# A change to a kernel

A Trainium2 kernel in Tile. Each change is traced through the code before it is run; then its result is given, and at the end why.

## The inputs

From the reference program:

~~~python
D_MODEL = 1024
BATCH = 1
SEQ = 256
DEPTH = 1
HEAD_DIM = 64
CONV_WIDTH = D_MODEL // 4
RET_WIDTH = D_MODEL // 4
ATT_WIDTH = D_MODEL // 2
MIX_WIDTH = CONV_WIDTH + RET_WIDTH + ATT_WIDTH
RET_HEADS = RET_WIDTH // HEAD_DIM
ATT_HEADS = ATT_WIDTH // HEAD_DIM
CONV_K = 31
RET_CHUNK = 128
MOBA_BLOCK = 256
MOBA_TOPK = 3
Q_CHUNK = 32
RMS_EPS = 1e-6
LN_EPS = 1e-5
NEG = -1e30
IN_SIZES = (CONV_WIDTH, CONV_WIDTH, CONV_WIDTH,
            RET_WIDTH, RET_WIDTH, RET_WIDTH, RET_WIDTH,
            ATT_WIDTH, ATT_WIDTH, ATT_WIDTH, ATT_WIDTH)
IN_WIDTH = sum(IN_SIZES)
SPLIT_POINTS = tuple(int(s) for s in np.cumsum(IN_SIZES)[:-1])
kernel_name = "hymba_conv_retention_moba_hybrid"
_drawn_inputs = setup_inputs
def setup_inputs(seed: int = 0) -> dict:
    key = jax.random.key(seed)
    ks = jax.random.split(key, 12)
    f32 = jnp.float32
    x = jax.random.normal(ks[0], (BATCH, SEQ, D_MODEL), f32)
    norm_g = 1.0 + 0.05 * jax.random.normal(ks[1], (DEPTH, D_MODEL), f32)
    w_in = jax.random.normal(ks[2], (DEPTH, D_MODEL, IN_WIDTH), f32) * D_MODEL ** -0.5
    conv_w = jax.random.normal(ks[3], (DEPTH, CONV_K, CONV_WIDTH), f32) * CONV_K ** -0.5
    conv_b = 0.02 * jax.random.normal(ks[4], (DEPTH, CONV_WIDTH), f32)
    conv_ln_g = 1.0 + 0.05 * jax.random.normal(ks[5], (DEPTH, CONV_WIDTH), f32)
    conv_ln_b = 0.02 * jax.random.normal(ks[6], (DEPTH, CONV_WIDTH), f32)
    conv_pw_w = jax.random.normal(ks[7], (DEPTH, CONV_WIDTH, CONV_WIDTH), f32) * CONV_WIDTH ** -0.5
    conv_pw_b = 0.02 * jax.random.normal(ks[8], (DEPTH, CONV_WIDTH), f32)
    w_out = jax.random.normal(ks[9], (DEPTH, MIX_WIDTH, D_MODEL), f32) * MIX_WIDTH ** -0.5
    final_g = 1.0 + 0.05 * jax.random.normal(ks[10], (D_MODEL,), f32)
    return {"x": x, "norm_g": norm_g, "w_in": w_in, "conv_w": conv_w, "conv_b": conv_b,
            "conv_ln_g": conv_ln_g, "conv_ln_b": conv_ln_b, "conv_pw_w": conv_pw_w,
            "conv_pw_b": conv_pw_b, "w_out": w_out, "final_g": final_g}
def setup_inputs(seed=0):
    import zlib
    import numpy as np
    out = dict(_drawn_inputs(seed))
    spreads = {}
    factors = {'conv_b': 8.0, 'conv_ln_g': 5.448, 'conv_ln_b': 8.0, 'conv_pw_b': 8.0}
    for name, (base, spread) in spreads.items():
        noise = np.random.default_rng([zlib.crc32(name.encode()), seed]).standard_normal(out[name].shape)
        drawn = base * np.exp(spread * noise) if base else spread * noise
        out[name] = __import__('jax').numpy.asarray(drawn.astype(out[name].dtype))
    for name, factor in factors.items():
        out[name] = (out[name] * factor).astype(out[name].dtype)
    return out
~~~

## The kernel

This version passes the check below.

~~~python
from contextlib import ExitStack
import numpy as np
import concourse.bass as bass
import concourse.tile as tile
from concourse import mybir
from concourse.masks import make_identity
from concourse._compat import with_exitstack
F32 = mybir.dt.float32
BF16 = mybir.dt.bfloat16
F32R = mybir.dt.float32r
AF = mybir.ActivationFunctionType
ALU = mybir.AluOpType
PSUM = bass.MemoryType.PSUM
P = 128
SEQ = 256
D = 1024
KC = D // P
HD = 64
TAPS = 31
RET_HEADS = 4
ATT_HEADS = 8
GW = 512
WARM = 8
RAW, PARTS = 7, 8
SPLIT_AHEAD, LOAD_AHEAD = 4, 6
ON_DVE = set(range(10))
FILL = {1: 4, 2: 5, 3: 3, 4: 4, 5: 4, 6: 4, 7: 4, 8: 4, 9: 5, 10: 4, 11: 4, 12: 4, 13: 4, 14: 4, 15: 5}
A_VAL, A_GLU, A_GATE, R_Q, R_K, R_V, R_GATE, M_Q, M_K, M_V, M_GATE = (
    0, 256, 512, 768, 1024, 1280, 1536, 1792, 2304, 2816, 3328)
ROW_GROUP = [(M_V, 512), (R_V, 256), (R_GATE, 256)]
SLOTS = [A_VAL, A_GLU, A_VAL + P, A_GLU + P, A_GATE, A_GATE + P,
         M_GATE, M_GATE + P, M_GATE + 2 * P, M_GATE + 3 * P, R_Q, R_K, R_Q + P, R_K + P,
         M_Q, M_K, M_Q + P, M_K + P, M_Q + 2 * P, M_K + 2 * P, M_Q + 3 * P, M_K + 3 * P]
NS = len(SLOTS)
POINT = 21
CH = 32
@with_exitstack
def hybrid(ctx: ExitStack, tc: tile.TileContext, xt, xn, wi, wo, taps, pw, fg, dec, dist, out):
    nc = tc.nc
    const = ctx.enter_context(tc.tile_pool(name="const", bufs=1))
    rawp = ctx.enter_context(tc.tile_pool(name="rawp", bufs=RAW))
    hlp = ctx.enter_context(tc.tile_pool(name="hlp", bufs=PARTS))
    work = ctx.enter_context(tc.tile_pool(name="work", bufs=2))
    psum = ctx.enter_context(tc.tile_pool(name="psum", bufs=7, space=PSUM))
    accp = ctx.enter_context(tc.tile_pool(name="accp", bufs=1, space=PSUM))
    ctx.enter_context(tc.manual_schedule())
    def bank(name):
        return psum.tile([P, 512], F32, name=name, tag="ps")
    w_of = lambda n: nc.const_aps.tensor(1.0, [P, n], BF16)
    p_warm = bank("p_warm")
    for _ in range(WARM):
        nc.tensor.matmul(p_warm, w_of(P), w_of(512), start=True, stop=True)
    tiny = const.tile([P, 2], F32, name="tiny")
    nc.gpsimd.memset(tiny, 0.0)
    nc.scalar.activation(tiny[:, 1:2], tiny[:, 0:1], AF.Silu)
    mhalf = const.tile([P, 8], F32, name="mhalf")
    nc.gpsimd.memset(mhalf, -0.5)
    ident = const.tile([P, P], F32, name="ident")
    make_identity(nc, ident)
    u = const.tile([P, 2, TAPS - 1 + SEQ], F32, name="u")
    nc.gpsimd.memset(u[:, :, :TAPS - 1], 0.0)
    units = []
    for k in range(KC):
        for i in range(2 if k < 2 else 1):
            n = GW if k < 2 else 2 * GW
            units.append((wi, k * 2 * GW + i * GW, n, f"g{k}_{i}"))
    ROWS = len(units)
    at_slot = {}
    for n in range(NS):
        if n == POINT:
            PW = len(units)
            units.append((pw, 0, 512, "pw"))
        at_slot[n] = len(units)
        units.append((wi, 2 * KC * GW + n * KC * P, KC * P, f"s{n}"))
    WO = len(units)
    units += [(wo, h * KC * GW + 2 * i * GW, 2 * GW, f"o{h}_{i}") for i in range(4) for h in range(2)]
    raws, parts = {}, {}
    def load(j):
        src, off, n, name = units[j]
        raws[j] = rawp.tile([P, 1024], F32, name="raw_" + name, tag="raw")[:, :n]
        nc.sync.dma_start(out=raws[j], in_=src[:, off:off + n])
    def high(j):
        n, name = units[j][2:]
        hi = hlp.tile([P, 1024], F32R, name="hi_" + name, tag="hi")[:, :n]
        lo = hlp.tile([P, 1024], F32R, name="lo_" + name, tag="lo")[:, :n]
        nc.scalar.copy(out=hi, in_=raws[j])
        parts[j] = hi, lo
    def low(j):
        hi, lo = parts[j]
        eng = nc.vector if j in ON_DVE else nc.gpsimd
        eng.tensor_tensor(out=lo, in0=raws.pop(j), in1=hi.bitcast(F32), op=ALU.subtract)
    at = {"load": 0, "split": 0}
    def ahead(j):
        while at["load"] < min(len(units), j + LOAD_AHEAD + 1) or at["split"] < min(len(units), j + SPLIT_AHEAD + 1):
            if at["split"] < min(at["load"], j + SPLIT_AHEAD + 1) and at["load"] - at["split"] >= RAW - 1 or \
                    at["load"] >= min(len(units), j + LOAD_AHEAD + 1):
                high(at["split"])
                low(at["split"])
                at["split"] += 1
            else:
                load(at["load"])
                extra.get(at["load"], lambda: None)()
                at["load"] += 1
    xt_sb = const.tile([P, CH + KC * SEQ], F32, name="xt_sb", tag="xt_dec")
    xh = const.tile([P, KC, SEQ], F32R, name="xh")
    xl = const.tile([P, KC, SEQ], F32R, name="xl")
    xn_sb = const.tile([P, 2, D], F32, name="xn_sb")
    ch = const.tile([P, CH], F32, name="ch")
    cb = [ch[:, 8 + c:9 + c] for c in range(2)]
    lng = [ch[:, 10 + c:11 + c] for c in range(2)]
    lnb = [ch[:, 12 + c:13 + c] for c in range(2)]
    pwb = [ch[:, 14 + c:15 + c] for c in range(2)]
    tp = const.tile([P, 2, TAPS], F32, name="tp")
    dec_sb = const.tile([P, RET_HEADS, 384], F32, name="dec_sb", tag="xt_dec")
    dist_sb = const.tile([P, 384], F32, name="dist_sb")
    fg_sb = const.tile([P, D], F32, name="fg_sb")
    def load_x(k):
        a, b = (0 if k == 0 else CH + k * SEQ), CH + (k + 1) * SEQ
        nc.sync.dma_start(out=xt_sb[:, a:b], in_=xt[:, a:b])
    def load_fg():
        nc.sync.dma_start(out=fg_sb, in_=bass.AP(tensor=fg.tensor, offset=fg.offset, ap=[[0, P], [1, D]]))
    extra = {ROWS + 2: lambda: nc.sync.dma_start(out=tp, in_=taps),
             ROWS + 8: lambda: nc.sync.dma_start(out=dec_sb, in_=dec),
             ROWS + 10: lambda: nc.sync.dma_start(out=dist_sb, in_=dist),
             WO + 7: load_fg}
    def x_chunk(k):
        src, g = xt_sb[:, CH + k * SEQ:CH + (k + 1) * SEQ], xt_sb[:, k:k + 1]
        if k == 0:
            nc.vector.tensor_scalar(xh[:, k], src, g, None, op0=ALU.mult)
        else:
            nc.scalar.activation(xh[:, k], src, AF.Copy, scale=g)
        nc.vector.scalar_tensor_tensor(xl[:, k], src, g, xh[:, k].bitcast(F32), op0=ALU.mult, op1=ALU.subtract)
    def rsqrt(dst, src, n, mul, add):
        t = work.tile([P, 8], F32, name="rs_t", tag="rs_t")[:, :n]
        nc.vector.tensor_scalar(t, src, mul, add, op0=ALU.mult, op1=ALU.add)
        nc.gpsimd.tensor_tensor(out=dst, in0=t, in1=mhalf[:, :n], op=ALU.pow)
    ss = const.tile([P, 2], F32, name="ss")
    rstd = const.tile([P, 2], F32, name="rstd")
    rb_sb = const.tile([P, SEQ], F32, name="rb_sb")
    def square(b):
        junk = work.tile([P, D], BF16, name="junk", tag="junk", bufs=1)
        nc.scalar.activation(junk, xn_sb[:, b], AF.Square, accum_out=ss[:, b:b + 1])
    def mm3(p, lh, ll, rh, rl, first, last):
        nc.tensor.matmul(p, lh, rh, start=first, stop=False)
        nc.tensor.matmul(p, ll, rh, start=False, stop=False)
        return nc.tensor.matmul(p, lh, rl, start=False, stop=last)
    pv = [bank(f"p_rows{b}") for b in range(4)]
    def rows(k, pieces):
        for w, part in ((0, 0), (0, 1), (1, 0)):
            for i, hi, lo in pieces:
                for b in range(2):
                    s = slice(b * P, (b + 1) * P)
                    nc.tensor.matmul(pv[2 * i + b], (xl if part else xh)[:, k, s], lo if w else hi,
                                     start=(k == 0 and w == 0 and part == 0), stop=(k == KC - 1 and w == 1))
    j = 0
    load_x(0)
    for k in range(KC):
        mine = [j, j + 1] if k < 2 else [j]
        for m in mine:
            load(m)
        if k < KC - 1:
            load_x(k + 1)
        if k in (3, 5):
            nc.sync.dma_start(out=xn_sb[:, k // 4], in_=xn[:, k // 4])
        high(mine[0])
        x_chunk(k)
        low(mine[0])
        for m in mine[1:]:
            high(m)
            low(m)
        if k in (5, 6):
            square(k - 5)
        if k == 6:
            rsqrt(rstd, ss, 2, 1.0 / D, 1e-6)
        if k < 2:
            for i, m in enumerate(mine):
                rows(k, [(i, *parts.pop(m))])
        else:
            hi, lo = parts.pop(j)
            rows(k, [(i, hi[:, i * GW:(i + 1) * GW], lo[:, i * GW:(i + 1) * GW]) for i in range(2)])
        j += len(mine)
    nc.vector.tensor_copy(out=ch, in_=xt_sb[:, :CH])
    at["load"] = at["split"] = ROWS
    ahead(ROWS - 1)
    rb = bank("p_rb")
    for b in range(2):
        nc.tensor.matmul(rb[:, b * P:(b + 1) * P], rstd[:, b:b + 1].to_broadcast([P, P]), ident, start=True, stop=True)
    nc.scalar.copy(out=rb_sb, in_=rb[:, :SEQ])
    mv = const.tile([P, 2, 512], F32, name="mv")
    rv = const.tile([P, 2, 256], F32, name="rv")
    rgate = const.tile([P, 2, 256], F32, name="rgate")
    for b in range(2):
        nc.scalar.activation(mv[:, b], pv[b], AF.Copy, scale=rstd[:, b:b + 1])
    for b in range(2):
        nc.scalar.activation(rgate[:, b], pv[2 + b][:, 256:], AF.Silu, scale=rstd[:, b:b + 1])
        nc.scalar.activation(rv[:, b], pv[2 + b][:, :256], AF.Copy, scale=rstd[:, b:b + 1])
    def cols(n, between):
        hi, lo = parts.pop(at_slot[n])
        p = bank(f"p_s{n}")[:, :SEQ]
        for k in range(KC):
            s = slice(k * P, (k + 1) * P)
            nc.tensor.matmul(p, hi[:, s], xh[:, k], start=(k == 0), stop=False)
            nc.tensor.matmul(p, hi[:, s], xl[:, k], start=False, stop=False)
        for f in between:
            f()
        for k in range(KC):
            s = slice(k * P, (k + 1) * P)
            nc.tensor.matmul(p, lo[:, s], xh[:, k], start=False, stop=(k == KC - 1))
        return p
    def scaled(dst, p):
        nc.vector.tensor_tensor(out=dst, in0=p, in1=rb_sb, op=ALU.mult)
    yh = const.tile([P, KC, SEQ], F32R, name="yh")
    yl = const.tile([P, KC, SEQ], F32R, name="yl")
    def put_y(c, src):
        nc.scalar.copy(out=yh[:, c], in_=src)
        nc.vector.tensor_tensor(out=yl[:, c], in0=src, in1=yh[:, c].bitcast(F32), op=ALU.subtract)
    gates = const.tile([P, 6, SEQ], F32, name="gates")
    sh = const.tile([P, 2, SEQ], F32R, name="sh")
    sll = const.tile([P, 2, SEQ], F32R, name="sll")
    acc = const.tile([P, 2, SEQ], F32, name="acc")
    sums = accp.tile([P, 2, SEQ], F32, name="sums")
    todo = []
    def glu(c, val, gl):
        sg = work.tile([P, SEQ], F32, name="sg", tag="sg", bufs=1)
        scaled(sg, gl)
        nc.scalar.activation(sg, sg, AF.Sigmoid)
        scaled(val, val)
        nc.vector.tensor_tensor(out=u[:, c, TAPS - 1:], in0=val, in1=sg, op=ALU.mult)
        todo.extend((c, t) for t in range(TAPS))
    def fill(n):
        for c, t in todo[:n]:
            w = tp[:, c, t:t + 1]
            if t == 0:
                nc.vector.tensor_scalar(sums[:, c], u[:, c, :SEQ], w, cb[c], op0=ALU.mult, op1=ALU.add)
            else:
                to = acc if t == TAPS - 1 else sums
                nc.vector.scalar_tensor_tensor(to[:, c], u[:, c, t:t + SEQ], w, sums[:, c],
                                               op0=ALU.mult, op1=ALU.add)
        del todo[:n]
    yn = const.tile([P, 2, 256], F32, name="yn", tag="yn_ro")
    def conv_norm():
        for b in range(2):
            p = bank(f"p_ln{b}")
            for c in range(2):
                nc.tensor.transpose(p[:, c * P:(c + 1) * P], acc[:, c, b * P:(b + 1) * P], ident)
            s6 = work.tile([P, 6], F32, name="ln_s", tag="ln_s")
            mvv = work.tile([P, 2], F32, name="ln_mv", tag="ln_mv")
            rs = work.tile([P, 1], F32, name="ln_r", tag="ln_r")
            nc.vector.bn_stats(out=s6, in_=p[:, :256])
            nc.vector.bn_aggr(out=mvv, in_=s6)
            rsqrt(rs, mvv[:, 1:2], 1, 1.0, 1e-5)
            norms.append((b, p, mvv, rs))
    norms = []
    def conv_back():
        for b, p, mvv, rs in norms:
            nc.vector.tensor_scalar(yn[:, b], p[:, :256], mvv[:, 0:1], rs, op0=ALU.subtract, op1=ALU.mult)
        for c in range(2):
            p = bank(f"p_z{c}")[:, :SEQ]
            for b in range(2):
                nc.tensor.transpose(p[:, b * P:(b + 1) * P], yn[:, b, c * P:(c + 1) * P], ident)
            nc.scalar.activation(sh[:, c], p, AF.Silu, bias=lnb[c], scale=lng[c])
            nc.scalar.activation(p, p, AF.Silu, bias=lnb[c], scale=lng[c])
            nc.vector.tensor_tensor(out=sll[:, c], in0=p, in1=sh[:, c].bitcast(F32), op=ALU.subtract)
    def conv_point():
        pwh, pwl = parts.pop(PW)
        for c in range(2):
            p = bank(f"p_pw{c}")[:, :SEQ]
            for k in range(2):
                s = slice(k * 256 + c * P, k * 256 + (c + 1) * P)
                mm3(p, pwh[:, s], pwl[:, s], sh[:, k], sll[:, k], k == 0, k == 1)
            nc.vector.scalar_tensor_tensor(p, p, pwb[c], gates[:, 4 + c], op0=ALU.add, op1=ALU.mult)
            put_y(c, p)
    rq, rk, st = {}, {}, {}
    def heads(p, name):
        t = work.tile([P, SEQ], F32, name=name, tag=name)
        scaled(t, p)
        return t
    def ret_scores(c):
        ps = [bank(f"p_st{2 * c + a}") for a in range(2)]
        for lhs, rhs, o, n in ((slice(0, P), slice(0, SEQ), 0, 256), (slice(P, SEQ), slice(P, SEQ), 256, P)):
            for a in range(2):
                r = slice(HD * a, HD * (a + 1))
                nc.tensor.matmul(ps[a][:, o:o + n], rk[c][r, lhs], rq[c][r, rhs], start=True, stop=True)
        for a in range(2):
            h = 2 * c + a
            st[h] = work.tile([P, 384], F32, name=f"st{h}", tag="st", bufs=4)
            nc.vector.tensor_tensor(out=st[h], in0=ps[a][:, :384], in1=dec_sb[:, h], op=ALU.mult)
    yr = const.tile([P, 2, 256], F32, name="yr")
    ro = {}
    def ret_values():
        ro[0] = const.tile([P, 2, SEQ], F32, name="ro", tag="yn_ro")
        for c in range(2):
            p = bank(f"p_rot{c}")
            for part in range(2):
                for h in (2 * c, 2 * c + 1):
                    r = slice(HD * (h % 2), HD * (h % 2) + HD)
                    hs = slice(h * HD, (h + 1) * HD)
                    if part == 0:
                        nc.tensor.matmul(p[r, :SEQ], rv[:, 0, hs], st[h][:, :SEQ], start=True, stop=False)
                    else:
                        nc.tensor.matmul(p[r, P:SEQ], rv[:, 1, hs], st[h][:, SEQ:], start=False, stop=True)
            nc.scalar.copy(out=ro[0][:, c], in_=p[:, :SEQ])
    rets = []
    def ret_norm():
        for b in range(2):
            p = bank(f"p_ro{b}")
            for c in range(2):
                nc.tensor.transpose(p[:, c * P:(c + 1) * P], ro[0][:, c, b * P:(b + 1) * P], ident)
            mv_ = work.tile([P, RET_HEADS, 2], F32, name="gn_mv", tag="gn_mv")
            for h in range(RET_HEADS):
                hs = slice(h * HD, (h + 1) * HD)
                s6 = work.tile([P, 6], F32, name="gn_s", tag="gn_s", bufs=4)
                nc.vector.bn_stats(out=s6, in_=p[:, hs])
                nc.vector.bn_aggr(out=mv_[:, h], in_=s6)
            rs = work.tile([P, RET_HEADS], F32, name="gn_r", tag="gn_r")
            rsqrt(rs, mv_[:, :, 1], RET_HEADS, 1.0, 1e-5)
            g3 = rgate[:, b].rearrange("p (h d) -> p h d", d=HD)
            nc.gpsimd.tensor_tensor(out=g3, in0=g3, in1=rs[:, :, None].to_broadcast([P, RET_HEADS, HD]), op=ALU.mult)
            p3 = p[:, :256].rearrange("p (h d) -> p h d", d=HD)
            nc.vector.tensor_tensor(out=p3, in0=p3, in1=mv_[:, :, 0:1].to_broadcast([P, RET_HEADS, HD]),
                                    op=ALU.subtract)
            rets.append(p)
    def ret_back():
        for b, p in enumerate(rets):
            nc.vector.tensor_tensor(out=yr[:, b], in0=p[:, :256], in1=rgate[:, b], op=ALU.mult)
        for c in range(2):
            p = bank(f"p_yr{c}")[:, :SEQ]
            for b in range(2):
                nc.tensor.transpose(p[:, b * P:(b + 1) * P], yr[:, b, c * P:(c + 1) * P], ident)
            put_y(2 + c, p)
    mq, mk, pt, pr, sms, bias = {}, {}, {}, {}, {}, {}
    def alibi(hp):
        for h in (2 * hp, 2 * hp + 1):
            bias[h] = work.tile([P, 384], F32, name=f"bias{h}", tag="bias", bufs=2)
            nc.scalar.mul(bias[h], dist_sb, -8.0 * 2.0 ** (-8.0 * (h + 1) / ATT_HEADS))
    def scores(hp):
        ps = [bank(f"p_sc{hp}{a}") for a in range(2)]
        for lhs, n, o in ((slice(P, 256), 256, 0), (slice(0, P), P, 256)):
            for a in range(2):
                r = slice(HD * a, HD * (a + 1))
                nc.tensor.matmul(ps[a][:, o:o + n], mq[hp][r, lhs], mk[hp][r, :n], start=True, stop=True)
        for a in range(2):
            h = 2 * hp + a
            lg = work.tile([P, 384], F32, name="lg", tag="lg")
            pr[h] = work.tile([P, 384], F32, name="pr", tag="pr", bufs=3)
            mn = work.tile([P, 2], F32, name="mn", tag="mn")
            sms[h] = work.tile([P, 2], F32, name="sm", tag="sm")
            for i, s in enumerate((slice(0, 256), slice(256, 384))):
                nc.vector.tensor_tensor_reduce(lg[:, s], ps[a][:, s], bias[h][:, s], -0.125, 3.0e38,
                                               ALU.add, ALU.min, mn[:, i:i + 1])
                nc.scalar.activation(pr[h][:, s], lg[:, s], AF.Exp, bias=mn[:, i:i + 1], scale=-1.0,
                                     accum_out=sms[h][:, i:i + 1])
    def soft(hp):
        for h in (2 * hp, 2 * hp + 1):
            ri = work.tile([P, 2], F32, name="ri", tag="ri")
            nc.vector.reciprocal(ri, sms[h])
            for i, s in enumerate((slice(0, 256), slice(256, 384))):
                nc.scalar.activation(pr[h][:, s], pr[h][:, s], AF.Copy, scale=ri[:, i:i + 1])
    def turn(hp):
        for a in range(2):
            h = 2 * hp + a
            p = bank(f"p_pt{h}")
            for o, s in ((0, 256), (P, 0), (256, P)):
                nc.tensor.transpose(p[:, o:o + P], pr[h][:, s:s + P], ident)
            pt[h] = work.tile([P, 384], F32, name="pt", tag="pt", bufs=2)
            (nc.scalar.copy if a else nc.vector.tensor_copy)(out=pt[h], in_=p[:, :384])
    def values(hp):
        p = bank(f"p_o{hp}")
        for part in range(2):
            for a in range(2):
                h = 2 * hp + a
                hs = slice(h * HD, (h + 1) * HD)
                r = slice(HD * a, HD * (a + 1))
                if part == 0:
                    nc.tensor.matmul(p[r, :256], mv[:, 0, hs], pt[h][:, :256], start=True, stop=False)
                else:
                    nc.tensor.matmul(p[r, P:256], mv[:, 1, hs], pt[h][:, 256:384], start=False, stop=True)
        p = p[:, :SEQ]
        nc.vector.tensor_tensor(out=p, in0=p, in1=gates[:, hp], op=ALU.mult)
        put_y(4 + hp, p)
    first, mid, then = {}, {}, {}
    def plan(table, n, f, *args):
        table.setdefault(n, []).append(lambda: f(*args))
    plan(mid, 12, ret_scores, 0)
    plan(mid, 14, ret_scores, 1)
    plan(mid, 16, ret_values)
    plan(mid, 17, ret_norm)
    plan(mid, 20, ret_back)
    plan(mid, 18, conv_norm)
    plan(mid, 20, conv_back)
    plan(then, POINT, conv_point)
    for hp in range(4):
        n = 16 + 2 * hp
        plan(first, n - 1, alibi, hp)
        plan(mid, n, scores, hp)
        plan(first, n + 1, soft, hp)
        plan(mid, n + 1, turn, hp)
        plan(mid, n + 2, values, hp)
    got = {}
    for n in range(NS):
        ahead(at_slot[n])
        for f in first.get(n, ()):
            f()
        p = got[n] = cols(n, mid.get(n, ()))
        if n < 4:
            if n % 2:
                glu(n // 2, got[n - 1], p)
        elif n < 10:
            g = gates[:, n if n < 6 else n - 6]
            scaled(g, p)
            nc.scalar.activation(g, g, AF.Silu)
        else:
            m = (n - 10) // 2 if n < 14 else (n - 14) // 2
            name = ("r" if n < 14 else "m") + ("k" if n % 2 else "q")
            {"rq": rq, "rk": rk, "mq": mq, "mk": mk}[name][m] = heads(p, name)
        for f in then.get(n, ()):
            f()
        fill(FILL.get(n, 0))
    ss2 = const.tile([P, 2, 3], F32, name="ss2")
    ps = {}
    def out_part(half, b, c0, k):
        p = ps[half, b, c0]
        n = p.shape[1]
        hi, lo = parts[WO + 2 * (k // 2) + half]
        c0 += (k % 2) * GW
        s = slice(b * P, (b + 1) * P)
        mm3(p, yh[:, k, s], yl[:, k, s], hi[:, c0:c0 + n], lo[:, c0:c0 + n], k == 0, k == KC - 1)
    keys = [(half, b, c0, n) for b in range(2) for half in range(2)
            for c0, n in (((0, 256), (256, 256)) if half and b else ((0, 512),))]
    for half, b, c0, n in keys:
        ps[half, b, c0] = bank(f"p_out{half}{b}{c0}")[:, :n]
    for k in range(4):
        ahead(WO + 2 * k)
        for f in first.get(NS + k, ()):
            f()
        for half, b, c0, _ in keys[:2]:
            out_part(half, b, c0, k)
        for f in mid.get(NS + k, ()):
            f()
        for half, b, c0, _ in keys[2:]:
            out_part(half, b, c0, k)
        for f in then.get(NS + k, ()):
            f()
    for b in range(2):
        rs = slice(b * P, (b + 1) * P)
        pieces = [key for key in ps if key[1] == b]
        t = work.tile([P, 2], F32, name="fin_t", tag="fin_t")
        r = work.tile([P, 1], F32, name="fin_r", tag="fin_r")
        for i, (half, _, c0) in enumerate(pieces):
            for k in range(4, 8):
                out_part(half, b, c0, k)
            p = ps[half, b, c0]
            n = p.shape[1]
            cs = slice(half * GW + c0, half * GW + c0 + n)
            y = xn_sb[:, b, cs]
            now, old = t[:, i % 2:i % 2 + 1], t[:, 1 - i % 2:2 - i % 2]
            nc.vector.tensor_tensor(out=y, in0=p, in1=y, op=ALU.add)
            if i != 2:
                junk = work.tile([P, D], BF16, name="junk", tag="junk", bufs=1)
                nc.scalar.activation(junk[:, :n], y, AF.Square, accum_out=ss2[:, b, i:i + 1])
            if i == 0:
                nc.gpsimd.tensor_tensor(out=y, in0=y, in1=fg_sb[:, cs], op=ALU.mult)
                nc.vector.tensor_scalar(now, ss2[:, b, 0:1], 1.0 / D, 1e-6, op0=ALU.mult, op1=ALU.add)
            elif i == 1:
                nc.vector.scalar_tensor_tensor(now, ss2[:, b, i:i + 1], 1.0 / D, old, op0=ALU.mult, op1=ALU.add)
            else:
                sq = work.tile([P, 256], F32, name="sq", tag="sq", bufs=1)
                nc.vector.tensor_tensor_reduce(sq, y, y, 1.0 / D, old, ALU.mult, ALU.add, now)
        nc.gpsimd.tensor_tensor(out=r, in0=now, in1=mhalf[:, :1], op=ALU.pow)
        for cs in (slice(0, 256), slice(256, GW)) if b else (slice(0, GW),):
            nc.scalar.activation(xn_sb[:, b, cs], xn_sb[:, b, cs], AF.Copy, scale=r)
            nc.scalar.dma_start(out=out[rs, cs], in_=xn_sb[:, b, cs])
        nc.vector.scalar_tensor_tensor(xn_sb[:, b, GW:], xn_sb[:, b, GW:], r, fg_sb[:, GW:],
                                       op0=ALU.mult, op1=ALU.mult)
        nc.sync.dma_start(out=out[rs, GW:], in_=xn_sb[:, b, GW:])
def _constants():
    h = np.arange(RET_HEADS, dtype=np.float64)
    log_g = np.log1p(-np.exp2(-5.0 - h))
    j = np.arange(P)[:, None]
    i = np.arange(SEQ)[None, :]
    diff = np.concatenate([i - j, (i - j)[:, :P]], axis=1).astype(np.float64)
    dec = np.where(diff >= 0, np.exp(log_g[:, None, None] * np.maximum(diff, 0.0)), 0.0) * HD ** -0.5
    p = np.arange(P)[:, None]
    d = np.concatenate([P + p - np.arange(SEQ)[None, :], p - np.arange(P)[None, :]], axis=1).astype(np.float64)
    dist = np.where(d >= 0, d, 1e35)
    return (np.ascontiguousarray(dec.transpose(1, 0, 2).astype(np.float32)), dist.astype(np.float32))
def kernel(x, norm_g, w_in, conv_w, conv_b, conv_ln_g, conv_ln_b, conv_pw_w, conv_pw_b, w_out, final_g):
    import concourse.bacc as _bacc
    from concourse.bass_utils import run_bass_kernel_spmd as _run
    f = lambda a: np.ascontiguousarray(np.asarray(a))
    x2 = f(x)[0]
    w3 = f(w_in)[0].reshape(KC, P, -1).transpose(1, 0, 2)
    groups = [ROW_GROUP] + [[(a, P)] for a in SLOTS]
    wi = np.concatenate(
        [np.concatenate([w3[:, :, a:a + n] for a, n in g], axis=2).reshape(P, -1) for g in groups], axis=1)
    wo3 = f(w_out)[0].reshape(KC, P, D).transpose(1, 0, 2)
    wo = np.concatenate([wo3[:, :, h * GW:(h + 1) * GW].reshape(P, -1) for h in range(2)], axis=1)
    by_part = lambda a: f(a)[0].reshape(-1, P).T
    chan = np.concatenate([by_part(norm_g), by_part(conv_b), by_part(conv_ln_g), by_part(conv_ln_b),
                           by_part(conv_pw_b), np.zeros((P, 16), np.float32)], axis=1)
    dec, dist = _constants()
    arrays = {
        "xt": np.concatenate([chan, x2.reshape(SEQ, KC, P).transpose(2, 1, 0).reshape(P, -1)], axis=1),
        "xn": x2.reshape(2, P, D).transpose(1, 0, 2),
        "wi": wi,
        "wo": wo,
        "taps": f(conv_w)[0].reshape(TAPS, 2, P).transpose(2, 1, 0),
        "pw": f(conv_pw_w)[0].reshape(2, P, 256).transpose(1, 0, 2).reshape(P, -1),
        "fg": f(final_g),
        "dec": dec,
        "dist": dist,
    }
    arrays = {"in_" + k: np.ascontiguousarray(v) for k, v in arrays.items()}
    nc = _bacc.Bacc("TRN2", target_bir_lowering=False, num_devices=1)
    args = [nc.dram_tensor(k, v.shape, mybir.dt.from_np(v.dtype), kind="ExternalInput").ap()
            for k, v in arrays.items()]
    args.append(nc.dram_tensor("out_0", (SEQ, D), F32, kind="ExternalOutput").ap())
    with tile.TileContext(nc, schedule_with_timeline_sim=True) as tc:
        hybrid(tc, *args)
    r = _run(nc, [arrays], core_ids=[0])
    return r.results[0]["out_0"].reshape(1, SEQ, D)
~~~

## The check

Each version is built for the chip and then run in the instruction-level simulator with its race detector on. The run must end, and the outputs must be finite and agree with the reference within bounds. A version can fail by a data race, a semaphore race, a deadlock, NaN or inf, wrong values, a read of memory that it has not written, or a refusal by the build. The simulator fills memory that was never written with NaN and refuses most reads of bytes that still belong to an earlier tile. Tile gives a tile its slot at its first write; tiles of one tag take their slots in the order in which the code first writes them, while other ready work may be reordered; a deadlock over slots is found when the kernel is built.

## Change 1, to the kernel above

~~~diff
--- before.py
+++ after.py
@@ -23,19 +23,19 @@
 WARM = 8
 RAW, PARTS = 7, 8
 SPLIT_AHEAD, LOAD_AHEAD = 4, 6
-ON_DVE = set(range(10))
-FILL = {1: 4, 2: 5, 3: 3, 4: 4, 5: 4, 6: 4, 7: 4, 8: 4, 9: 5, 10: 4, 11: 4, 12: 4, 13: 4, 14: 4, 15: 5}
+ON_DVE = set(range(11))
 A_VAL, A_GLU, A_GATE, R_Q, R_K, R_V, R_GATE, M_Q, M_K, M_V, M_GATE = (
     0, 256, 512, 768, 1024, 1280, 1536, 1792, 2304, 2816, 3328)
-ROW_GROUP = [(M_V, 512), (R_V, 256), (R_GATE, 256)]
-SLOTS = [A_VAL, A_GLU, A_VAL + P, A_GLU + P, A_GATE, A_GATE + P,
-         M_GATE, M_GATE + P, M_GATE + 2 * P, M_GATE + 3 * P, R_Q, R_K, R_Q + P, R_K + P,
-         M_Q, M_K, M_Q + P, M_K + P, M_Q + 2 * P, M_K + 2 * P, M_Q + 3 * P, M_K + 3 * P]
-NS = len(SLOTS)
-POINT = 21
+FIRST = [(A_VAL, P), (A_GLU, P), (A_VAL + P, P), (A_GLU + P, P), (R_V, 256), (R_GATE, 256)]
+STEPS = ["rq0", "rk0", "rq1", "rk1", "ag0", "ag1"] + [f"mv{i}" for i in range(4)] + \
+    [f"mg{i}" for i in range(4)] + ["mq0", "pw"] + [f"{a}{i}" for i in range(4) for a in ("mq", "mk")][1:]
+SLOT = {"rq": R_Q, "rk": R_K, "ag": A_GATE, "mq": M_Q, "mk": M_K}
+ROW = {"mv": M_V, "mg": M_GATE}
 CH = 32
+FILL = {"rq0": 4, "rk0": 5, "rq1": 4, "rk1": 4, "ag0": 4, "ag1": 5, "mv0": 5, "mv1": 5, "mv2": 5, "mv3": 5, "mg0": 5,
+        "mg1": 5, "mg2": 6}
 @with_exitstack
-def hybrid(ctx: ExitStack, tc: tile.TileContext, xt, xn, wi, wo, taps, pw, fg, dec, dist, out):
+def hybrid(ctx: ExitStack, tc: tile.TileContext, xt, xn, wi, wo, taps, pw, fg, dec, bias, out):
     nc = tc.nc
     const = ctx.enter_context(tc.tile_pool(name="const", bufs=1))
     rawp = ctx.enter_context(tc.tile_pool(name="rawp", bufs=RAW))
@@ -52,7 +52,7 @@
         nc.tensor.matmul(p_warm, w_of(P), w_of(512), start=True, stop=True)
     tiny = const.tile([P, 2], F32, name="tiny")
     nc.gpsimd.memset(tiny, 0.0)
-    nc.scalar.activation(tiny[:, 1:2], tiny[:, 0:1], AF.Silu)
+    nc.scalar.activation(tiny[:, 1:2], tiny[:, 0:1], AF.Sigmoid)
     mhalf = const.tile([P, 8], F32, name="mhalf")
     nc.gpsimd.memset(mhalf, -0.5)
     ident = const.tile([P, P], F32, name="ident")
@@ -65,13 +65,14 @@
             n = GW if k < 2 else 2 * GW
             units.append((wi, k * 2 * GW + i * GW, n, f"g{k}_{i}"))
     ROWS = len(units)
-    at_slot = {}
-    for n in range(NS):
-        if n == POINT:
-            PW = len(units)
-            units.append((pw, 0, 512, "pw"))
-        at_slot[n] = len(units)
-        units.append((wi, 2 * KC * GW + n * KC * P, KC * P, f"s{n}"))
+    at_step, off = {}, KC * 2 * GW
+    for name in STEPS:
+        at_step[name] = len(units)
+        if name == "pw":
+            units.append((pw, 0, 512, name))
+        else:
+            units.append((wi, off, 2 * GW, name))
+            off += 2 * GW
     WO = len(units)
     units += [(wo, h * KC * GW + 2 * i * GW, 2 * GW, f"o{h}_{i}") for i in range(4) for h in range(2)]
     raws, parts = {}, {}
@@ -112,16 +113,21 @@
     pwb = [ch[:, 14 + c:15 + c] for c in range(2)]
     tp = const.tile([P, 2, TAPS], F32, name="tp")
     dec_sb = const.tile([P, RET_HEADS, 384], F32, name="dec_sb", tag="xt_dec")
-    dist_sb = const.tile([P, 384], F32, name="dist_sb")
+    bias_sb = {0: const.tile([P, 4, 384], F32, name="bias0")}
     fg_sb = const.tile([P, D], F32, name="fg_sb")
     def load_x(k):
         a, b = (0 if k == 0 else CH + k * SEQ), CH + (k + 1) * SEQ
         nc.sync.dma_start(out=xt_sb[:, a:b], in_=xt[:, a:b])
     def load_fg():
         nc.sync.dma_start(out=fg_sb, in_=bass.AP(tensor=fg.tensor, offset=fg.offset, ap=[[0, P], [1, D]]))
-    extra = {ROWS + 2: lambda: nc.sync.dma_start(out=tp, in_=taps),
-             ROWS + 8: lambda: nc.sync.dma_start(out=dec_sb, in_=dec),
-             ROWS + 10: lambda: nc.sync.dma_start(out=dist_sb, in_=dist),
+    def load_bias(i):
+        if i:
+            bias_sb[i] = const.tile([P, 4, 384], F32, name="bias1", tag="xt_dec")
+        nc.sync.dma_start(out=bias_sb[i], in_=bias[:, 4 * i:4 * i + 4])
+    extra = {ROWS + 1: lambda: nc.sync.dma_start(out=tp, in_=taps),
+             ROWS + 3: lambda: nc.sync.dma_start(out=dec_sb, in_=dec),
+             ROWS + 9: lambda: load_bias(0),
+             ROWS + 13: lambda: load_bias(1),
              WO + 7: load_fg}
     def x_chunk(k):
         src, g = xt_sb[:, CH + k * SEQ:CH + (k + 1) * SEQ], xt_sb[:, k:k + 1]
@@ -144,14 +150,19 @@
         nc.tensor.matmul(p, lh, rh, start=first, stop=False)
         nc.tensor.matmul(p, ll, rh, start=False, stop=False)
         return nc.tensor.matmul(p, lh, rl, start=False, stop=last)
-    pv = [bank(f"p_rows{b}") for b in range(4)]
-    def rows(k, pieces):
+    pa = [bank(f"p_a{i}")[:, :SEQ] for i in range(4)]
+    pv = [bank(f"p_rv{b}") for b in range(2)]
+    def first_block(k, pieces):
         for w, part in ((0, 0), (0, 1), (1, 0)):
             for i, hi, lo in pieces:
-                for b in range(2):
-                    s = slice(b * P, (b + 1) * P)
-                    nc.tensor.matmul(pv[2 * i + b], (xl if part else xh)[:, k, s], lo if w else hi,
-                                     start=(k == 0 and w == 0 and part == 0), stop=(k == KC - 1 and w == 1))
+                wt, xs = lo if w else hi, xl if part else xh
+                flags = dict(start=(k == 0 and w == 0 and part == 0), stop=(k == KC - 1 and w == 1))
+                if i == 0:
+                    for c in range(4):
+                        nc.tensor.matmul(pa[c], wt[:, c * P:(c + 1) * P], xs[:, k], **flags)
+                else:
+                    for b in range(2):
+                        nc.tensor.matmul(pv[b], xs[:, k, b * P:(b + 1) * P], wt, **flags)
     j = 0
     load_x(0)
     for k in range(KC):
@@ -174,10 +185,10 @@
             rsqrt(rstd, ss, 2, 1.0 / D, 1e-6)
         if k < 2:
             for i, m in enumerate(mine):
-                rows(k, [(i, *parts.pop(m))])
+                first_block(k, [(i, *parts.pop(m))])
         else:
             hi, lo = parts.pop(j)
-            rows(k, [(i, hi[:, i * GW:(i + 1) * GW], lo[:, i * GW:(i + 1) * GW]) for i in range(2)])
+            first_block(k, [(i, hi[:, i * GW:(i + 1) * GW], lo[:, i * GW:(i + 1) * GW]) for i in range(2)])
         j += len(mine)
     nc.vector.tensor_copy(out=ch, in_=xt_sb[:, :CH])
     at["load"] = at["split"] = ROWS
@@ -187,16 +198,12 @@
         nc.tensor.matmul(rb[:, b * P:(b + 1) * P], rstd[:, b:b + 1].to_broadcast([P, P]), ident, start=True, stop=True)
     nc.scalar.copy(out=rb_sb, in_=rb[:, :SEQ])
     mv = const.tile([P, 2, 512], F32, name="mv")
+    mg = const.tile([P, 2, 512], F32, name="mg")
     rv = const.tile([P, 2, 256], F32, name="rv")
     rgate = const.tile([P, 2, 256], F32, name="rgate")
-    for b in range(2):
-        nc.scalar.activation(mv[:, b], pv[b], AF.Copy, scale=rstd[:, b:b + 1])
-    for b in range(2):
-        nc.scalar.activation(rgate[:, b], pv[2 + b][:, 256:], AF.Silu, scale=rstd[:, b:b + 1])
-        nc.scalar.activation(rv[:, b], pv[2 + b][:, :256], AF.Copy, scale=rstd[:, b:b + 1])
-    def cols(n, between):
-        hi, lo = parts.pop(at_slot[n])
-        p = bank(f"p_s{n}")[:, :SEQ]
+    def slot(name, between):
+        hi, lo = parts.pop(at_step[name])
+        p = bank("p_" + name)[:, :SEQ]
         for k in range(KC):
             s = slice(k * P, (k + 1) * P)
             nc.tensor.matmul(p, hi[:, s], xh[:, k], start=(k == 0), stop=False)
@@ -207,6 +214,24 @@
             s = slice(k * P, (k + 1) * P)
             nc.tensor.matmul(p, lo[:, s], xh[:, k], start=False, stop=(k == KC - 1))
         return p
+    row_banks = {}
+    def row(name, between):
+        hi, lo = parts.pop(at_step[name])
+        g, i = name[:2], int(name[2])
+        if i == 0:
+            row_banks[g] = [bank(f"p_{g}{b}") for b in range(2)]
+        for w in range(2):
+            if w:
+                for f in between:
+                    f()
+            for k in (2 * i, 2 * i + 1):
+                s = slice((k % 2) * GW, (k % 2 + 1) * GW)
+                for part in range(2 - w):
+                    for b in range(2):
+                        nc.tensor.matmul(row_banks[g][b], (xl if part else xh)[:, k, b * P:(b + 1) * P],
+                                         (lo if w else hi)[:, s], start=(k == 0 and w == 0 and part == 0),
+                                         stop=(k == KC - 1 and w == 1))
+        return row_banks[g]
     def scaled(dst, p):
         nc.vector.tensor_tensor(out=dst, in0=p, in1=rb_sb, op=ALU.mult)
     yh = const.tile([P, KC, SEQ], F32R, name="yh")
@@ -214,7 +239,7 @@
     def put_y(c, src):
         nc.scalar.copy(out=yh[:, c], in_=src)
         nc.vector.tensor_tensor(out=yl[:, c], in0=src, in1=yh[:, c].bitcast(F32), op=ALU.subtract)
-    gates = const.tile([P, 6, SEQ], F32, name="gates")
+    agate = const.tile([P, 2, SEQ], F32, name="agate")
     sh = const.tile([P, 2, SEQ], F32R, name="sh")
     sll = const.tile([P, 2, SEQ], F32R, name="sll")
     acc = const.tile([P, 2, SEQ], F32, name="acc")
@@ -237,7 +262,7 @@
                 nc.vector.scalar_tensor_tensor(to[:, c], u[:, c, t:t + SEQ], w, sums[:, c],
                                                op0=ALU.mult, op1=ALU.add)
         del todo[:n]
-    yn = const.tile([P, 2, 256], F32, name="yn", tag="yn_ro")
+    yn = const.tile([P, 2, 256], F32, name="yn")
     def conv_norm():
         for b in range(2):
             p = bank(f"p_ln{b}")
@@ -262,13 +287,13 @@
             nc.scalar.activation(p, p, AF.Silu, bias=lnb[c], scale=lng[c])
             nc.vector.tensor_tensor(out=sll[:, c], in0=p, in1=sh[:, c].bitcast(F32), op=ALU.subtract)
     def conv_point():
-        pwh, pwl = parts.pop(PW)
+        pwh, pwl = parts.pop(at_step["pw"])
         for c in range(2):
             p = bank(f"p_pw{c}")[:, :SEQ]
             for k in range(2):
                 s = slice(k * 256 + c * P, k * 256 + (c + 1) * P)
                 mm3(p, pwh[:, s], pwl[:, s], sh[:, k], sll[:, k], k == 0, k == 1)
-            nc.vector.scalar_tensor_tensor(p, p, pwb[c], gates[:, 4 + c], op0=ALU.add, op1=ALU.mult)
+            nc.vector.scalar_tensor_tensor(p, p, pwb[c], agate[:, c], op0=ALU.add, op1=ALU.mult)
             put_y(c, p)
     rq, rk, st = {}, {}, {}
     def heads(p, name):
@@ -286,26 +311,15 @@
             st[h] = work.tile([P, 384], F32, name=f"st{h}", tag="st", bufs=4)
             nc.vector.tensor_tensor(out=st[h], in0=ps[a][:, :384], in1=dec_sb[:, h], op=ALU.mult)
     yr = const.tile([P, 2, 256], F32, name="yr")
-    ro = {}
+    rets = []
     def ret_values():
-        ro[0] = const.tile([P, 2, SEQ], F32, name="ro", tag="yn_ro")
-        for c in range(2):
-            p = bank(f"p_rot{c}")
-            for part in range(2):
-                for h in (2 * c, 2 * c + 1):
-                    r = slice(HD * (h % 2), HD * (h % 2) + HD)
-                    hs = slice(h * HD, (h + 1) * HD)
-                    if part == 0:
-                        nc.tensor.matmul(p[r, :SEQ], rv[:, 0, hs], st[h][:, :SEQ], start=True, stop=False)
-                    else:
-                        nc.tensor.matmul(p[r, P:SEQ], rv[:, 1, hs], st[h][:, SEQ:], start=False, stop=True)
-            nc.scalar.copy(out=ro[0][:, c], in_=p[:, :SEQ])
-    rets = []
-    def ret_norm():
         for b in range(2):
             p = bank(f"p_ro{b}")
-            for c in range(2):
-                nc.tensor.transpose(p[:, c * P:(c + 1) * P], ro[0][:, c, b * P:(b + 1) * P], ident)
+            for h in range(RET_HEADS):
+                hs = slice(h * HD, (h + 1) * HD)
+                nc.tensor.matmul(p[:, hs], st[h][:, b * P:(b + 1) * P], rv[:, 0, hs], start=True, stop=(b == 0))
+                if b:
+                    nc.tensor.matmul(p[:, hs], st[h][:, SEQ:], rv[:, 1, hs], start=False, stop=True)
             mv_ = work.tile([P, RET_HEADS, 2], F32, name="gn_mv", tag="gn_mv")
             for h in range(RET_HEADS):
                 hs = slice(h * HD, (h + 1) * HD)
@@ -328,94 +342,104 @@
             for b in range(2):
                 nc.tensor.transpose(p[:, b * P:(b + 1) * P], yr[:, b, c * P:(c + 1) * P], ident)
             put_y(2 + c, p)
-    mq, mk, pt, pr, sms, bias = {}, {}, {}, {}, {}, {}
-    def alibi(hp):
-        for h in (2 * hp, 2 * hp + 1):
-            bias[h] = work.tile([P, 384], F32, name=f"bias{h}", tag="bias", bufs=2)
-            nc.scalar.mul(bias[h], dist_sb, -8.0 * 2.0 ** (-8.0 * (h + 1) / ATT_HEADS))
+    mq, mk, pt, pr, sms, po = {}, {}, {}, {}, {}, {}
     def scores(hp):
         ps = [bank(f"p_sc{hp}{a}") for a in range(2)]
         for lhs, n, o in ((slice(P, 256), 256, 0), (slice(0, P), P, 256)):
             for a in range(2):
                 r = slice(HD * a, HD * (a + 1))
                 nc.tensor.matmul(ps[a][:, o:o + n], mq[hp][r, lhs], mk[hp][r, :n], start=True, stop=True)
+        sms[hp] = work.tile([P, 2, 2], F32, name="sm", tag="sm")
         for a in range(2):
             h = 2 * hp + a
-            lg = work.tile([P, 384], F32, name="lg", tag="lg")
-            pr[h] = work.tile([P, 384], F32, name="pr", tag="pr", bufs=3)
-            mn = work.tile([P, 2], F32, name="mn", tag="mn")
-            sms[h] = work.tile([P, 2], F32, name="sm", tag="sm")
-            for i, s in enumerate((slice(0, 256), slice(256, 384))):
-                nc.vector.tensor_tensor_reduce(lg[:, s], ps[a][:, s], bias[h][:, s], -0.125, 3.0e38,
-                                               ALU.add, ALU.min, mn[:, i:i + 1])
-                nc.scalar.activation(pr[h][:, s], lg[:, s], AF.Exp, bias=mn[:, i:i + 1], scale=-1.0,
-                                     accum_out=sms[h][:, i:i + 1])
-    def soft(hp):
-        for h in (2 * hp, 2 * hp + 1):
-            ri = work.tile([P, 2], F32, name="ri", tag="ri")
-            nc.vector.reciprocal(ri, sms[h])
-            for i, s in enumerate((slice(0, 256), slice(256, 384))):
-                nc.scalar.activation(pr[h][:, s], pr[h][:, s], AF.Copy, scale=ri[:, i:i + 1])
+            pr[h] = work.tile([P, 384], F32, name="pr", tag="st", bufs=4)
+            mn = work.tile([P, 2], F32, name="mn", tag="mn", bufs=4)
+            for b, s in ((1, slice(0, 256)), (0, slice(256, 384))):
+                nc.vector.tensor_tensor_reduce(ps[a][:, s], ps[a][:, s], bias_sb[h // 4][:, h % 4, s], -0.125, 3.0e38,
+                                               ALU.add, ALU.min, mn[:, b:b + 1])
+                nc.scalar.activation(pr[h][:, s], ps[a][:, s], AF.Exp, bias=mn[:, b:b + 1], scale=-1.0,
+                                     accum_out=sms[hp][:, b, a:a + 1])
     def turn(hp):
         for a in range(2):
             h = 2 * hp + a
             p = bank(f"p_pt{h}")
             for o, s in ((0, 256), (P, 0), (256, P)):
                 nc.tensor.transpose(p[:, o:o + P], pr[h][:, s:s + P], ident)
-            pt[h] = work.tile([P, 384], F32, name="pt", tag="pt", bufs=2)
+            pt[h] = work.tile([P, 384], F32, name="pt", tag="pt", bufs=3)
             (nc.scalar.copy if a else nc.vector.tensor_copy)(out=pt[h], in_=p[:, :384])
+        ri = work.tile([P, 2, 2], F32, name="ri", tag="ri")
+        nc.vector.reciprocal(ri, sms[hp])
+        sms[hp] = ri
     def values(hp):
-        p = bank(f"p_o{hp}")
-        for part in range(2):
+        p = bank(f"p_o{hp}")[:, :SEQ].rearrange("p (b c) -> p b c", c=P)
+        for b in range(2):
             for a in range(2):
                 h = 2 * hp + a
-                hs = slice(h * HD, (h + 1) * HD)
-                r = slice(HD * a, HD * (a + 1))
-                if part == 0:
-                    nc.tensor.matmul(p[r, :256], mv[:, 0, hs], pt[h][:, :256], start=True, stop=False)
-                else:
-                    nc.tensor.matmul(p[r, P:256], mv[:, 1, hs], pt[h][:, 256:384], start=False, stop=True)
-        p = p[:, :SEQ]
-        nc.vector.tensor_tensor(out=p, in0=p, in1=gates[:, hp], op=ALU.mult)
+                hs, d = slice(h * HD, (h + 1) * HD), slice(a * HD, (a + 1) * HD)
+                nc.tensor.matmul(p[:, b, d], pt[h][:, b * P:(b + 1) * P], mv[:, 0, hs], start=True, stop=(b == 0))
+                if b:
+                    nc.tensor.matmul(p[:, b, d], pt[h][:, 256:], mv[:, 1, hs], start=False, stop=True)
+        p4 = p.rearrange("p b (a d) -> p b a d", d=HD)
+        nc.vector.tensor_tensor(out=p4, in0=p4, in1=sms[hp][:, :, :, None].to_broadcast([P, 2, 2, HD]), op=ALU.mult)
+        po[hp] = work.tile([P, 2, P], F32, name="po", tag="po")
+        nc.vector.tensor_tensor(out=po[hp], in0=p, in1=mg[:, :, hp * P:(hp + 1) * P], op=ALU.mult)
+    def back(hp):
+        p = bank(f"p_y{hp}")[:, :SEQ]
+        for b in range(2):
+            nc.tensor.transpose(p[:, b * P:(b + 1) * P], po[hp][:, b], ident)
         put_y(4 + hp, p)
     first, mid, then = {}, {}, {}
-    def plan(table, n, f, *args):
-        table.setdefault(n, []).append(lambda: f(*args))
-    plan(mid, 12, ret_scores, 0)
-    plan(mid, 14, ret_scores, 1)
-    plan(mid, 16, ret_values)
-    plan(mid, 17, ret_norm)
-    plan(mid, 20, ret_back)
-    plan(mid, 18, conv_norm)
-    plan(mid, 20, conv_back)
-    plan(then, POINT, conv_point)
+    def plan(table, name, f, *args):
+        table.setdefault(name, []).append(lambda: f(*args))
+    def after(name, n):
+        order = [s for s in STEPS if s != "pw"] + [f"o{k}" for k in range(4)]
+        return order[order.index(name) + n]
+    for c in range(2):
+        plan(mid, after(f"rk{c}", 1), ret_scores, c)
+    plan(mid, "mv0", ret_values)
+    plan(mid, "mv2", ret_back)
+    plan(then, "mg2", conv_norm)
+    plan(then, "mg3", conv_back)
+    plan(mid, "mq1", conv_point)
     for hp in range(4):
-        n = 16 + 2 * hp
-        plan(first, n - 1, alibi, hp)
-        plan(mid, n, scores, hp)
-        plan(first, n + 1, soft, hp)
-        plan(mid, n + 1, turn, hp)
-        plan(mid, n + 2, values, hp)
-    got = {}
-    for n in range(NS):
-        ahead(at_slot[n])
-        for f in first.get(n, ()):
+        k = f"mk{hp}"
+        plan(mid, after(k, 1), scores, hp)
+        plan(then, after(k, 2), turn, hp)
+        plan(mid, after(k, 3), values, hp)
+        plan(mid, after(k, 4), back, hp)
+    glu(0, pa[0], pa[1])
+    glu(1, pa[2], pa[3])
+    for b in range(2):
+        nc.scalar.activation(rgate[:, b], pv[b][:, 256:], AF.Silu, scale=rstd[:, b:b + 1])
+        nc.scalar.activation(rv[:, b], pv[b][:, :256], AF.Copy, scale=rstd[:, b:b + 1])
+    for name in STEPS:
+        g, i = name[:2], name[-1]
+        ahead(at_step[name])
+        for f in first.get(name, ()):
             f()
-        p = got[n] = cols(n, mid.get(n, ()))
-        if n < 4:
-            if n % 2:
-                glu(n // 2, got[n - 1], p)
-        elif n < 10:
-            g = gates[:, n if n < 6 else n - 6]
-            scaled(g, p)
-            nc.scalar.activation(g, g, AF.Silu)
+        between = mid.get(name, ())
+        if g == "pw":
+            for f in between:
+                f()
+        elif g in ROW:
+            ps = row(name, between)
+            if i == "3":
+                for b in range(2):
+                    if g == "mv":
+                        nc.scalar.activation(mv[:, b], ps[b], AF.Copy, scale=rstd[:, b:b + 1])
+                    else:
+                        nc.scalar.activation(mg[:, b], ps[b], AF.Silu, scale=rstd[:, b:b + 1])
         else:
-            m = (n - 10) // 2 if n < 14 else (n - 14) // 2
-            name = ("r" if n < 14 else "m") + ("k" if n % 2 else "q")
-            {"rq": rq, "rk": rk, "mq": mq, "mk": mk}[name][m] = heads(p, name)
-        for f in then.get(n, ()):
+            p = slot(name, between)
+            if g == "ag":
+                t = agate[:, int(i)]
+                scaled(t, p)
+                nc.scalar.activation(t, t, AF.Silu)
+            else:
+                {"rq": rq, "rk": rk, "mq": mq, "mk": mk}[g][int(i)] = heads(p, g)
+        for f in then.get(name, ()):
             f()
-        fill(FILL.get(n, 0))
+        fill(FILL.get(name, 0))
     ss2 = const.tile([P, 2, 3], F32, name="ss2")
     ps = {}
     def out_part(half, b, c0, k):
@@ -431,15 +455,13 @@
         ps[half, b, c0] = bank(f"p_out{half}{b}{c0}")[:, :n]
     for k in range(4):
         ahead(WO + 2 * k)
-        for f in first.get(NS + k, ()):
-            f()
         for half, b, c0, _ in keys[:2]:
             out_part(half, b, c0, k)
-        for f in mid.get(NS + k, ()):
+        for f in mid.get(f"o{k}", ()):
             f()
         for half, b, c0, _ in keys[2:]:
             out_part(half, b, c0, k)
-        for f in then.get(NS + k, ()):
+        for f in then.get(f"o{k}", ()):
             f()
     for b in range(2):
         rs = slice(b * P, (b + 1) * P)
@@ -482,15 +504,21 @@
     dec = np.where(diff >= 0, np.exp(log_g[:, None, None] * np.maximum(diff, 0.0)), 0.0) * HD ** -0.5
     p = np.arange(P)[:, None]
     d = np.concatenate([P + p - np.arange(SEQ)[None, :], p - np.arange(P)[None, :]], axis=1).astype(np.float64)
-    dist = np.where(d >= 0, d, 1e35)
-    return (np.ascontiguousarray(dec.transpose(1, 0, 2).astype(np.float32)), dist.astype(np.float32))
+    slopes = 8.0 * 2.0 ** (-8.0 * (np.arange(ATT_HEADS) + 1.0) / ATT_HEADS)
+    bias = -slopes[:, None] * np.where(d >= 0, d, 1e35)[:, None, :]
+    return (np.ascontiguousarray(dec.transpose(1, 0, 2).astype(np.float32)), bias.astype(np.float32))
 def kernel(x, norm_g, w_in, conv_w, conv_b, conv_ln_g, conv_ln_b, conv_pw_w, conv_pw_b, w_out, final_g):
     import concourse.bacc as _bacc
     from concourse.bass_utils import run_bass_kernel_spmd as _run
     f = lambda a: np.ascontiguousarray(np.asarray(a))
     x2 = f(x)[0]
     w3 = f(w_in)[0].reshape(KC, P, -1).transpose(1, 0, 2)
-    groups = [ROW_GROUP] + [[(a, P)] for a in SLOTS]
+    groups = [FIRST]
+    for name in STEPS:
+        if name[:2] in SLOT:
+            groups.append([(SLOT[name[:2]] + int(name[2]) * P, P)])
+        elif name[-1] == "0" and name[:2] in ROW:
+            groups.append([(ROW[name[:2]], GW)])
     wi = np.concatenate(
         [np.concatenate([w3[:, :, a:a + n] for a, n in g], axis=2).reshape(P, -1) for g in groups], axis=1)
     wo3 = f(w_out)[0].reshape(KC, P, D).transpose(1, 0, 2)
@@ -498,7 +526,7 @@
     by_part = lambda a: f(a)[0].reshape(-1, P).T
     chan = np.concatenate([by_part(norm_g), by_part(conv_b), by_part(conv_ln_g), by_part(conv_ln_b),
                            by_part(conv_pw_b), np.zeros((P, 16), np.float32)], axis=1)
-    dec, dist = _constants()
+    dec, bias = _constants()
     arrays = {
         "xt": np.concatenate([chan, x2.reshape(SEQ, KC, P).transpose(2, 1, 0).reshape(P, -1)], axis=1),
         "xn": x2.reshape(2, P, D).transpose(1, 0, 2),
@@ -508,7 +536,7 @@
         "pw": f(conv_pw_w)[0].reshape(2, P, 256).transpose(1, 0, 2).reshape(P, -1),
         "fg": f(final_g),
         "dec": dec,
-        "dist": dist,
+        "bias": bias,
     }
     arrays = {"in_" + k: np.ascontiguousarray(v) for k, v in arrays.items()}
     nc = _bacc.Bacc("TRN2", target_bir_lowering=False, num_devices=1)
~~~

### Trace

1. Hunks, in order.
   - Constants: `ON_DVE` grows by one. `SLOTS` becomes `STEPS`, and `FILL` is keyed by step name. `FIRST` puts the conv value/glu columns and `R_V`, `R_GATE` in the first block.
   - Signature: `dist` becomes `bias`. The warm activation becomes Sigmoid.
   - Units: `at_step` replaces `at_slot`, with a running `off` into `wi`.
   - SBUF: `dist_sb` is replaced by `bias0` [P,4,384] and by `bias1` on tag `xt_dec`. The `extra` indices move.
   - First block: four `pa` banks and two `pv` banks.
   - `mg` is added. `cols` becomes `slot`, and `row` holds two banks over four steps.
   - `gates` shrinks to `agate`, and `yn` loses its shared tag.
   - `ret_values` works in row layout and absorbs the norm.
   - Attention: `scores` works in place in PSUM, `pr` uses tag `st`, `pt` has 3 slots, and `po` and `back` are new.
   - Plan: tables keyed by name, with `conv_norm` in `then` at "mg2" and `conv_back` in `then` at "mg3". The main loop and the output loop follow.
   - Host: `groups` and the `bias` array.

2. Does the `wi` layout match the units? `FIRST` is 4*128+256+256 = 1024 columns for each k, so `k * 2 * GW + i * GW` gives the four conv tiles for i=0 and rv/rgate for i=1. `off` starts at 8192. A slot group is 8*128 = 1024 columns. A row group is 8*512 = 4096 columns, four steps of 1024. The host loop emits the row group once, at "mv0", and mv1..mv3 follow directly. "pw" does not advance `off`. For step i, `row` takes k = 2i and 2i+1 from the halves of its unit. The layout closes.

3. Are there enough PSUM banks at the start? `p_warm` + 4 `pa` + 2 `pv` = 7. `rb` takes the warm bank once its matmuls end. With `sums` in its own pool, the count is 8. `glu(0, pa[0], pa[1])` pairs A_VAL with A_GLU, and c=1 pairs `pa[2]` with `pa[3]`. Each `pa` tile is 256 columns in its own bank, so the `start` flags of different groups do not meet.

4. Does any start flag clear an open group in a shared bank? In `ret_values` with b=1, each head issues `start=True` and then `start=False` before the next head's start. The Trainium skill's PSUM page says `first_mm` clears bits and not data, so a finished head keeps its values. `values` runs its b/a pieces the same way. In `row` the two banks hold one group each: start occurs only at k=0, w=0, part 0, and `between` writes other banks. This closes.

5. Tag `xt_dec`: xt_sb (8320 bytes), then dec_sb, then bias1 (6144 each). dec is loaded at ROWS+3 inside `ahead(ROWS - 1)`, which comes after `tensor_copy(out=ch, in_=xt_sb[:, :CH])`, the last xt_sb reader. bias1 is loaded at ROWS+13, reached by `ahead` at j = ROWS+7 (mv1). The last dec_sb reader is `ret_scores(1)`, at the step after rk1, which is ag0 (index 4), so it is earlier. bias0 at ROWS+9 comes well before `scores(0)`. No cycle shows.

6. SBUF space in bytes, with small tiles padded to 32.
   - const: 32+32+512+2304+8320+3*8192+128+256+6144+4096+32+32+1024+2*4096+2*2048+2*8192+2048+2*2048+2048+2048+2048+32 = 88480.
   - rawp 28672; hlp 65536.
   - work: rs_t 64, junk 2048, sg 1024, ln tiles 192, head tiles 8192, st 6144, gn tiles 256, mn 128, sm 64, pt 4608, ri 64, po 2048, fin 128, sq 1024, about 25984.
   - Total 208672, against about 208 KiB. It fits, and it is about 2.5 KB below the old total, since `lg`, `bias`, the separate `pr` slots and most of `gates` are gone.

7. Attention slots. `st`/`pr` has 4 buffers. The st tiles end with `ret_values` at mv0, and each `scores` takes two. `turn(hp)` precedes `scores(hp+2)`. `pt` has 3 slots, and `values(hp)` at after(k,3) comes before `turn(hp+1)` in `then` of after(k,4). `sms[hp]` is replaced by `ri` in `turn`, after its Exp writers and before `values`. `po` is written in `values` and read one step later. Each in-place `tensor_tensor_reduce` has one PSUM input (`ps[a]`) and one SBUF input, with fp32 output, which the PSUM page allows for VectorE.

8. Output phase. For hp=3, after(mk3,1..4) = o0, o1, o2, o3: scores in mid of o0, turn in then of o1, values in mid of o2, back in mid of o3. `yh[:, 7]` is first read in the k=4..7 loop, afterwards. Banks at o0: 2 out, then values(2) 1 and scores(3) 2, then 3 more out; released ones turn over. Five out banks leave two for turn, values and back. This closes.

9. Is `acc` complete when `conv_norm` reads it? `todo` holds 62 entries: (0,0..30), then (1,0..30). Only t=30 writes `acc`: `to = acc if t == TAPS - 1 else sums`. Running sums of `FILL`: rq0 4, rk0 9, rq1 13, rk1 17, ag0 21, ag1 26, mv0 31, mv1 36, mv2 41, mv3 46, mg0 51, mg1 56, mg2 62. Entry 30 (c=0, t=30) is done at mv0, so `acc[:, 0]` is written. Entries 56..61 are c=1, t=25..30, and belong to mg2's fill.

10. What is the order within step mg2? The loop ends with `for f in then.get(name, ()): f()` and then `fill(FILL.get(name, 0))`. `plan(then, "mg2", conv_norm)` therefore runs before the last six taps. `conv_norm` issues `nc.tensor.transpose(p[:, c * P:(c + 1) * P], acc[:, c, b * P:(b + 1) * P], ident)` for c=1 with 56 taps done. No line before it writes `acc[:, 1]`: there is no memset, and `acc` has its own const slot. In the old kernel `conv_norm` was in `mid` at 18, with `FILL` ending at 15, so all 62 taps preceded it.

11. Could scheduling repair this? Dependencies follow program order: the tap-30 write of `acc[:, 1]` is traced after the transposes, so it becomes a write after a read and is made to wait for them. The tile already has its slot through `acc[:, 0]`, so nothing stalls for lack of a slot. The transposes read 256 columns never written, on every schedule. The fill is NaN, which would reach `bn_stats` if the read were let through.

12. Remaining place: `conv_back` in then of mg3 and `conv_point` in mid of mq1 follow their producers. pw parts are split by `ahead` at the pw step, before mq1. The host `bias` is finite: slope at most 4 times 1e35.

13. Weighing. Layout, banks, tags and space close. The one certain fault is the read of `acc[:, 1]` in `conv_norm` before its only writer. Its root is a read of never-written memory; NaN is the consequence, so it ranks second as a label. The forecast is a failure by that read.

Verdict before the run: it reads memory that it has not written, or goes out of bounds (chance of passing: 3 in 100).

### Result

The version produced NaN or inf.

~~~text
NonfiniteError: p_ln0_886 has 16384 nan elements, 50%
~~~

## Trying a fix

Steps 9 and 10 found it. In `p_ln0`, the c=1 transpose of unwritten `acc[:, 1]` fills 128 of the 256 columns `bn_stats` reads: 128*128 = 16384 elements, the message's 50%. `conv_norm` must follow mg2's `fill` and precede `conv_back`; mid of mg3 does both.

~~~diff
--- before.py
+++ after.py
@@ -399,5 +399,5 @@
     plan(mid, "mv0", ret_values)
     plan(mid, "mv2", ret_back)
-    plan(then, "mg2", conv_norm)
+    plan(mid, "mg3", conv_norm)
     plan(then, "mg3", conv_back)
     plan(mid, "mq1", conv_point)
~~~

All 62 taps are traced by the end of mg2, so both channels of `acc` are written before the transposes. During mg3 the two row banks and two `p_ln` banks make 4 of 7, and `conv_back` still finds two entries in `norms`. No SBUF tile grows. The remaining risk is a later fault in the rewritten attention or output phase that the NaN hid; recounting its slots and layouts shows none. Chance of passing: 90 in 100.

The patched version passed the check.

The run confirms that, with `conv_norm` in `mid` of "mg3", the check passes; the patched version was not run on a chip. The patch cures the fault: all 62 taps are traced before the transposes, and every printed change but that placement stays. The norm is traced later than change 1 had it, in mg3 and no longer in mg2. Raising mg1's entry of `FILL` from 5 to 11 and dropping mg2's would be another place to mend.

## Why change 1 failed

The rule that decides the case is that a dependency follows the traced order: a writer traced after a reader is only a later write, and no schedule moves it in front. It rests on the call order in the step loop, where the `then` table runs before `fill`. In the first kernel these lines were protected by `FILL` ending at 15 and `conv_norm` standing at mid 18.

A chip would be harmed (not run): the bytes would be stale, and the statistics cover all 256 channels, so both halves come out wrong.

The trace in hindsight. The cause was right, the way of failing was not. Steps 9 and 10 decided it and hold. Step 13 expected "a failure by that read", with NaN ranked second. The simulator let the read through, and the run ended on NaN in a PSUM tile; step 11 had left this open with "if the read were let through". The space total of 208672 bytes in step 6 and the load of `bias1` at mv1 in step 5 recount. The pass of the patched version agrees, for the simulator, with what steps 3 to 8 conclude of banks, tags, space and slots; it does not check each count. Step 12 places the split of the pw parts in `ahead` at the pw step, which is too late: with `SPLIT_AHEAD` at 4, the `ahead` call of mg1 already traces it. Both places come before mq1, so nothing turned on it.

To carry over. When work is spread over steps by a count table and its consumer is planned by step name, sum the table up to the consumer's step and check whether that step's own share is traced before or after the consumer.
